# A change to a kernel

A Trainium2 kernel in Tile. Each change is traced through the code before it is run; then its result is given, and at the end why.

## The inputs

From the reference program:

~~~python
D_MODEL = 2048
BATCH = 1
SEQ = 256
DEPTH = 1
GRID_W = 64
CTX_LEN = 256
NORM_EPS = 1e-6
RW_HEADS = 16
RW_HEAD_DIM = 64
RW_WIDTH = RW_HEADS * RW_HEAD_DIM
RW_DECAY_RANK = 96
RW_ICLR_RANK = 96
RW_GATE_RANK = 64
RW_GN_EPS = 64e-5
RW_COLS = 3 * RW_WIDTH + 2 * RW_DECAY_RANK + 2 * RW_ICLR_RANK + RW_GATE_RANK
RW_SPLITS = (RW_WIDTH, 2 * RW_WIDTH, 3 * RW_WIDTH, 3 * RW_WIDTH + 2 * RW_DECAY_RANK,
             3 * RW_WIDTH + 2 * RW_DECAY_RANK + 2 * RW_ICLR_RANK)
GDN_HEADS = 8
GDN_HEAD_DIM = 128
GDN_WIDTH = GDN_HEADS * GDN_HEAD_DIM
GDN_CONV = 5
GDN_CHUNK = 64
GDN_CONV_COLS = 3 * GDN_WIDTH
GDN_AB_COLS = 4 * GDN_HEADS
GATE_COLS = 2 * D_MODEL
IN_SPLITS = (RW_COLS, RW_COLS + GDN_CONV_COLS, RW_COLS + GDN_CONV_COLS + GDN_WIDTH,
             RW_COLS + GDN_CONV_COLS + GDN_WIDTH + GDN_AB_COLS)
N_IN = IN_SPLITS[-1] + GATE_COLS
FFN_HIDDEN = -(-8 * D_MODEL // (3 * 256)) * 256
kernel_name = 'hybrid_rwkv7_gdn_dit_block'
~~~

The reference program's inputs, by name, type and shape:

~~~text
x: float32 [1, 256, 2048]
c: float32 [1, 2048]
ctx: float32 [1, 256, 2048]
c_ctx: float32 [2048]
w_ada: float32 [1, 2048, 12288]
b_ada: float32 [1, 12288]
norm1_w: float32 [1, 2048]
w_in: float32 [1, 2048, 11744]
rw_mu: float32 [1, 3520]
rw_w0: float32 [1, 2, 1024]
rw_w2: float32 [1, 2, 96, 1024]
rw_a0: float32 [1, 2, 1024]
rw_a2: float32 [1, 2, 96, 1024]
rw_g2: float32 [1, 64, 1024]
rw_k_k: float32 [1, 1024]
rw_k_a: float32 [1, 1024]
rw_r_k: float32 [1, 16, 64]
rw_ln_w: float32 [1, 1024]
rw_ln_b: float32 [1, 1024]
gdn_conv_w: float32 [1, 5, 3072]
gdn_a_log: float32 [1, 2, 8]
gdn_dt_bias: float32 [1, 2, 8]
gdn_norm_w: float32 [1, 128]
merge_p_a: float32 [1, 1024, 2048]
merge_p_b: float32 [1, 1024, 2048]
w_out: float32 [1, 2048, 2048]
norm2_w: float32 [1, 2048]
ffn_w_gate_up: float32 [1, 2048, 11264]
ffn_w_down: float32 [1, 5632, 2048]
final_norm_w: float32 [2048]
~~~

## The kernel

This version passes the check below. Parts that the changes do not touch are left out, as marked.

~~~python
import itertools
from contextlib import ExitStack
import numpy as np
import concourse.bacc as bacc
import concourse.bass as bass
import concourse.tile as tile
from concourse import mybir
from concourse.bass_utils import run_bass_kernel_spmd
F32 = mybir.dt.float32
F32R = mybir.dt.float32r
AF = mybir.ActivationFunctionType
ALU = mybir.AluOpType
PSUM = bass.MemoryType.PSUM
DRAM = bass.MemoryType.DRAM
P = 128
D = 2048
KT = D // P
T = 256
HID = 5632
NH = HID // P
NPAIR = 8
NGH = 8
DECAY = 0.6065306597126334
GATES_A, GATES_B = (6, 2, 3, 3, 0, 1, 4, 3), (2, 2, 0, 1, 0, 2, 10, 1)
RANK = dict(cast=-94, lowrank=-64, prepare=59, grams=34, inverse=-56, values=6, scan=-39, begin=196, head_scan=145, head_inverse=100, head_grams=123, decays=137, tokens=77, features=120, gate_out=137, lowrank_out=105, row_tile=486)
LAT = dict(dma=2.04, hop=0.255, own=0.092, grp=32, cg=4, turn=0.17)
LNEXP = "natural_log_exp_and_others"
SIGM = "sigmoid_and_others"
UNIT = 64 * 64 + 64
_C = {}
# ... lines 31 to 36 left out
NC_COLS = _n
_P = {}
# ... lines 39 to 44 left out
NP_COLS = _n
def const_array():
    c = np.zeros((P, NC_COLS), np.float32)
    def put(name, a):
        lo, hi = _C[name]
        c[:, lo:hi] = np.asarray(a, np.float32).reshape(P, hi - lo)
# ... lines 51 to 58 left out
    same = (i % 16)[:, None] == np.arange(16)[None]
# ... lines 60 to 70 left out
class Places:
    def __init__(self, pool, arena, *tags):
        self.pool, self.slots, at = pool, {}, 0
        for tag, n, bufs in tags:
            self.slots[tag] = itertools.cycle([arena[:, at + n * i:at + n * i + n] for i in range(bufs)])
            at += n * bufs
    def tile(self, shape, dtype, tag=None, name=None, bufs=1):
        tag = tag or name
        if tag not in self.slots:
            return self.pool.tile(shape, dtype, tag=tag, name=name, bufs=bufs)
        t = next(self.slots[tag])[:, :int(np.prod(shape[1:]))]
        ax = "abcd"[:len(shape) - 1]
        return t.rearrange(f"p ({' '.join(ax)}) -> p {' '.join(ax)}", **dict(zip(ax, shape[1:])))
HOP = LAT['hop']
class Op:
    def __init__(self, lane, cost, call, kind=None):
        self.lane, self.cost, self.call, self.kind = lane, cost, call, kind
class Lane:
    def __init__(self, engine, fixed, each, own, psum=0.0):
        self.engine, self.fixed, self.each, self.own, self.psum = engine, fixed, each, own, psum
# ... lines 91 to 119 left out
def slow(op):
    op.cost += 1.3
    return op
def quad(ops):
    for o in ops:
        o.cost *= 0.5
    return ops
class Loads:
    def __init__(self, queue):
        self.queue, self.free = queue, 0.0
    def __call__(self, out, src, slow=1.0):
        self.queue.dma_start(out, src)
        cost = int(np.prod(out.shape)) * 4 / 360e3 * slow
        self.free = max(self.free, weave.now) + cost
        return self.free + LAT["dma"] - weave.now
class Banks:
    def __init__(self, pool, tag, n):
        self.pool, self.tag, self.free = pool, tag, [0.0] * n
    def tile(self):
        return self.pool.tile([P, 512], F32, tag=self.tag, name=self.tag)
class Weave:
    def __init__(self):
        self.work, self.free, self.done, self.now, self.kind = [], {}, {}, 0.0, "split"
    def add(self, rank, gen, at=None):
        now = self.now
        w = [rank, gen, None, now if at is None else at, None, None]
        self.work.append(w)
        self.step(w, None)
        self.now = now
# ... lines 149 to 163 left out
    def there(self, w):
        x = w[5]
        if isinstance(x, tuple) and isinstance(x[0], Banks):
            return len(x[0].free) >= len(x)
        return bool(x.free) if isinstance(x, Banks) else x in self.done
    def take(self, w):
        x = w[5]
        w[5] = None
        if isinstance(x, tuple) and isinstance(x[0], Banks):
            w[3] = max([w[3]] + [b.free.pop(0) for b in x])
            return [b.tile() for b in x]
        if isinstance(x, Banks):
            w[3] = max(w[3], x.free.pop(0))
            return x.tile()
        w[3] = max(w[3], self.done[x] + HOP)
    def ready(self, *name):
        self.done[name] = self.now
    def release(self, banks):
        banks.free.append(self.now)
# ... lines 183 to 223 left out
def emit(ctx: ExitStack, tc, A, out, dbg=None):
    nc = tc.nc
    V, S, G, Q = nc.vector, nc.scalar, nc.gpsimd, nc.sync
    E = nc.tensor
# ... lines 228 to 233 left out
    cst = ent(tc.tile_pool(name="cst", bufs=1))
    wp = ent(tc.tile_pool(name="wp", bufs=2))
    pmm = ent(tc.tile_pool(name="pmm", bufs=3, space=PSUM))
    pa = ent(tc.tile_pool(name="pa", bufs=2, space=PSUM))
    pi = ent(tc.tile_pool(name="pi", bufs=1, space=PSUM))
    psq = ent(tc.tile_pool(name="psq", bufs=2, space=PSUM))
    dpool = ent(tc.tile_pool(name="dpool", bufs=1, space=DRAM))
    C = cst.tile([P, NC_COLS], F32, name="C")
    Q.dma_start(C, A["consts"])
    PR = cst.tile([P, NP_COLS], F32, name="PR")
    Q.dma_start(PR, A["prm"])
    def c_(name):
        return C[:, _C[name][0]:_C[name][1]]
    def p_(name, i=None, rows=P):
        lo, hi = _P[name]
        if i is None:
            return PR[:rows, lo:hi]
        return PR[:rows, lo + i:lo + i + 1]
# ... lines 252 to 260 left out
    def pst(pool, tag, shape=None):
        return pool.tile([P, 512], F32, tag=tag, name=tag)
    mod = cst.tile([P, 96], F32, name="mod")
    NMU = 29
    om = cst.tile([P, NMU], F32, name="om")
    mq = cst.tile([P, NMU, 4], F32, name="mq")
    mc = cst.tile([P, NMU, 2], F32, name="mc")
# ... lines 268 to 273 left out
    omka = cst.tile([P, 8], F32, name="omka")
    V.tensor_scalar(omka, p_("ka"), -1.0, 1.0, ALU.mult, ALU.add)
    scanm = cst.tile([P, 512], mybir.dt.bfloat16, name="scanm")
    V.memset(scanm, 1.0)
    zero = cst.tile([P, 130], F32, name="zero")
# ... lines 279 to 282 left out
    def load_w(src, M, nk, kchunk=8, ks=0):
# ... lines 284 to 286 left out
        for k0, k1 in zip([ks] + ends, ends):
# ... lines 288 to 290 left out
            raw = wpool[-1].tile([P, 8, P], F32, tag="wraw", name="wraw", bufs=1) if len(wpool) > 1 and piece % 4 == 3 else \
                wp.tile([P, 8, P], F32, tag="wraw", name="wraw", bufs=3)
            hi, lo = (pool.tile([P, 8, P], F32R, tag=t, name=t, bufs=2) for t in ("whi", "wlo"))
# ... lines 294 to 301 left out
    def gemm(ps, wt, X, n, first=True, last=True):
        Xh, Xl = X
        for i, (k, hi, lo) in enumerate(wt):
            E.matmul(ps, hi, Xh[:, k, :n], start=first and i == 0, stop=False)
            E.matmul(ps, hi, Xl[:, k, :n], start=False, stop=False)
            E.matmul(ps, lo, Xh[:, k, :n], start=False, stop=last and i == len(wt) - 1)
    def split(hi, lo, src):
        S.copy(hi, src)
        V.tensor_sub(lo, src, hi.bitcast(F32))
    hx_ctx = ExitStack()
    hx = hx_ctx.enter_context(tc.tile_pool(name="hx", bufs=1, side="right"))
    H2 = (hx.tile([P, KT, 2, T], F32R, name="hxh"), hx.tile([P, KT, 2, T], F32R, name="hxl"))
    HX = tuple(t.rearrange("p k a t -> p k (a t)") for t in H2)
    def rms_scale(pool, parts, n, name, keep=False):
        ps = pst(pa, "pa")
        for i, sq in enumerate(parts):
            E.matmul(ps[:, :n], ones, sq, start=i == 0, stop=i == len(parts) - 1)
        r = pool.tile([P, n], F32, tag=name, name=name)
        S.activation(r, ps[:, :n], AF.Ln, bias=eps, scale=1.0 / D)
        if keep:
            two = pst(psq, "s")
            S.activation(two[:, :n], r, AF.Exp, scale=-0.5)
        S.activation(r, r, AF.Exp, scale=-0.5)
        return (two[:, :n], r) if keep else r
    def square_sum(pool, src, acc, first):
        sq = pool.tile([P, T], F32, tag="sq", name="sq", bufs=3)
        S.activation(acc if first else sq, src, AF.Square)
        return sq
    ck = cst.tile([P, KT, 2], F32, name="ck")
    Q.dma_start(ck, A["ck"])
    S.activation(ck, ck, AF.Silu)
    scr = [dpool.tile([2 * 8 * 2 * UNIT], F32, name=f"scr{i}") for i in range(2)]
    tscr = [dpool.tile([2 * 8 * 2 * UNIT], F32, name=f"tscr{i}") for i in range(2)]
    NE = 8
    with tc.tile_pool(name="p0", bufs=1) as p0, \
            tc.manual_schedule(engines={mybir.EngineType.PE, mybir.EngineType.DVE, mybir.EngineType.Activation,
                                        mybir.EngineType.SP}):
        modc = p0.tile([P, 32], F32, name="modc")
        xt = p0.tile([P, KT, T], F32, name="xt")
        ct = p0.tile([P, KT, T], F32, name="ct")
        ckr = p0.tile([P, KT, 2, 16], F32, name="ckr")
        low = [pst(pi, "pi"), pst(pmm, "mm"), pst(psq, "s"), pst(psq, "s"), pst(pmm, "mm"), pst(pa, "pa")]
        LOWS = ((0, P, 512), (P, P, 512), (2 * P, P, 512), (3 * P, 96, 512), (480, P, 512), (608, P, T))
        NL = 736
        aws, lws = {}, {}
        def load_ada(e, c):
            w = aws[e, c] = p0.tile([P, 4, 4, P], F32, tag="aw", name="aw", bufs=6)
            Q.dma_start(w, A["ada_first"][e, :, 4 * c:4 * c + 4])
        def load_low(e):
            lws[e] = [wp.tile([P, 8, P], F32, tag="wraw", name="wraw", bufs=3).rearrange("p k m -> p (k m)")[:, :NL]
                      for _ in range(2)]
            for k in range(2):
                Q.dma_start(lws[e][k], A["w_low"][e, :, k])
# ... lines 355 to 361 left out
        ps = pst(pa, "pa")
        for k in range(KT):
            sq = p0.tile([P, 2, T], F32, tag="sq", name="sq", bufs=4)
# ... lines 365 to 368 left out
        rs = p0.tile([P, 2, T], F32, name="rs")
        S.preload_act_table_set(LNEXP)
        V.tensor_copy(rs.rearrange("p a t -> p (a t)"), ps)
        ps = pst(pa, "pa")
        E.matmul(ps, ones, rs.rearrange("p a t -> p (a t)"), start=True, stop=True)
        S.activation(rs.rearrange("p a t -> p (a t)"), ps, AF.Ln, bias=eps, scale=1.0 / (32 * D))
        S.activation(rs, rs, AF.Exp, scale=-0.5)
        s1 = p0.tile([P, 2, 16], F32, name="s1")
        def ada_part(ps, e, c):
            for i in range(4):
                k = 4 * c + i
                for g in range(4):
                    E.matmul(ps[32 * g:32 * g + 32, 0:P], ckr[:, k].rearrange("p a b -> p (a b)"), aws[e, c][:, i, g],
                             start=k == 0, stop=k == KT - 1)
        def rows_of(e, ps, between):
            rows = p0.tile([P, 2, T], F32, tag="sq", name="rows", bufs=4)[:, 0, 0:P]
# ... lines 385 to 402 left out
        def low_split(e):
            res = []
            for k in range(2):
                pool = p0 if e % 2 else wp
                hi, lo = (pool.tile([P, 8, P] if pool is wp else [P, NL], F32R, tag=f"{t}{k}" if pool is p0 else t, name=t,
                                    bufs=1 if pool is p0 else 2) for t in ("whi", "wlo"))
                if pool is wp:
                    hi, lo = (t.rearrange("p k m -> p (k m)")[:, :NL] for t in (hi, lo))
                S.copy(hi, lws[e][k])
                V.tensor_sub(lo, lws[e][k], hi.bitcast(F32))
                res.append((hi, lo))
            return res
        def low_products(e, w):
            for ps, (o, m, n) in zip(low, LOWS):
                for k in range(2):
                    gemm(ps[:m, :n], [(2 * e + k, w[k][0][:, o:o + m], w[k][1][:, o:o + m])], HX, n,
                         e == 0 and k == 0, e == NE - 1 and k == 1)
                yield
        TILES = ((0, 0, 0, 0), (1, 1, 1, 1), (1, 1, 1, 1), (0, 2, 1, 1), (0, 1, 2, 1),
                 (0, 2, 1, 1), (0, 1, 2, 1), (0, 1, 1, 1), (0, 2, 1, 1))
        before = None
# ... lines 424 to 445 left out
    def shift(ps, M, j, dst, ctx_part=True):
# ... lines 447 to 450 left out
        def add(o, i, sc):
            return v.scalar_tensor_tensor(o, i, sc, o, ALU.mult, ALU.add)
# ... lines 453 to 459 left out
    def blocks(t, n):
        a = t[0:16]
        return bass.AP(a.tensor, a.offset, [[1040, n], [64, 16], [1, 16]])
    def unit_rows(t, h, u0, nu):
        a = t[0:16]
        return bass.AP(a.tensor, a.offset + (2 * u0 + h) * UNIT, [[64, 64], [2 * UNIT, nu], [1, 64]])
    def invert(pool, Lt, parts, nu, which, full, fill):
        h2 = nu // 2
        late = 0.0 if nu == 16 else 1.2
        sl, tl = scr[which], tscr[which]
        T0 = pool.tile([P, nu, 64], F32, tag="iv0", name="T0")
        Tx = pool.tile([P, nu, 64], F32, tag="ivx", name="Tx", bufs=2)
        us = (slice(0, h2), slice(h2, nu))
        flip = T0[:, us[0]]
        for h in range(2):
# ... lines 475 to 478 left out
            for u0, ap in parts(h, 1):
                w = dq(unit_rows(sl, h, h2 + u0, ap.shape[1]), ap, 2)
        yield w + late
        nb = nu * 8
        xt = pool.tile([P, 512], F32, tag="XT", name="XT")
        X, TT = (xt[:, i:i + 256].rearrange("p (a b) -> p a b", a=16) for i in (0, 256))
        w = dq(X[:nb], blocks(sl, nb), 2)
        yield fill.memset(TT, 0.0)
        yield fill.memset(xt[:, 256::17], 1.0)
        yield w + late
        prod = pool.tile([P, 64], F32, tag="prod", name="prod")
        for j in range(15):
            n, m = 15 - j, j + 1
            pr = prod[:nb, :n * m].rearrange("p (i c) -> p i c", c=m)
            yield v.tensor_mul(pr, X[:nb, j + 1:, j:j + 1].to_broadcast([nb, n, m]),
                               TT[:nb, j:j + 1, :m].to_broadcast([nb, n, m]))
            yield v.tensor_add(TT[:nb, j + 1:, :m], TT[:nb, j + 1:, :m], pr)
        yield dq(blocks(tl, nb), TT[:nb], 2)
        for h in range(2):
            r = slice(64 * h, 64 * h + 64)
            dq(T0[r, us[0]], unit_rows(tl, h, 0, h2), 2)
            w = dq(Tx[r, us[1]], unit_rows(tl, h, h2, h2), 2)
        yield w + late
        yield v.transpose(Tx[:, us[0]], T0[:, us[0]])
        yield v.transpose(T0[:, us[1]], Tx[:, us[1]])
        def N_(h, u):
            return T0[64 * h:64 * h + 64, u, :]
        def Nt_(h, u):
            return Tx[64 * h:64 * h + 64, u, :]
        fours = [(h, u, 32 * b, slice(64 * h + 32 * b, 64 * h + 32 * b + 32)) for u in range(nu) for h in range(2) for b in range(2)]
        Qm = xt[:, :16 * nu].rearrange("p (u c) -> p u c", c=16)
        ps = yield pib
        pv = ps[:, 0:32 * nu].rearrange("p (k u c) -> p k u c", k=2, c=16)
        yield [e.matmul(pv[r, 0, u], Lt(h, u)[b:b + 32, b:b + 32], T0[r, u, b + 16 * (u // h2):b + 16 * (u // h2) + 16],
                        start=True, stop=True) for h, u, b, r in fours]
        for d in range(2):
            yield v.scalar_tensor_tensor(Qm[:, us[d]], pv[:, 0, us[d]], low16[:, d:d + 1],
                                         eye16[:, d].unsqueeze(1).to_broadcast([P, h2, 16]), ALU.mult, ALU.add)
        if nu == 16:
            yield [e.matmul(pv[64 * h:64 * h + 64, 1, u], Tx[64 * h:64 * h + 64, u, :], Qm[64 * h:64 * h + 64, u, :],
                            start=True, stop=True) for u in range(nu) for h in range(2)]
        else:
            yield [e.matmul(pv[r, 1, u], Tx[r, u, b:b + 32], Qm[r, u, :], start=True, stop=True) for h, u, b, r in fours]
        for h in range(2):
            yield [(s.copy if h else v.tensor_copy)(T0[r, us[d], b + 16 * d:b + 16 * d + 16], pv[r, 1, us[d]])
                   for d in range(2) for b in (0, 32) for r in (slice(64 * h + b, 64 * h + b + 32),)]
        weave.release(pib)
        yield v.transpose(Tx, T0)
        quads = []
        for i in range(h2):
            for h in range(2):
                for d in range(2):
                    src, dst = 2 * h + d, 2 * h + 1 - d
                    quads.append((i, h, h2 * d + i, slice(32 * src, 32 * src + 32), slice(32 * dst, 32 * dst + 32),
                                  slice(32 * d, 32 * d + 32), slice(32 - 32 * d, 64 - 32 * d)))
        def out(t, d, h, ps, low):
            rows = slice(64 * h + 32 * d, 64 * h + 32 * d + 32) if low else slice(64 * h + 32 - 32 * d, 64 * h + 64 - 32 * d)
            cols = slice(32 - 32 * d, 64 - 32 * d) if low else slice(32 * d, 32 * d + 32)
            return (s.copy if h else v.tensor_copy)(t[rows, us[d], cols],
                                                    ps[rows, 0:32 * h2].rearrange("p (i c) -> p i c", c=32))
        ps = yield pib
        yield [e.matmul(ps[dst, 32 * i:32 * i + 32], Lt(h, u)[cs, cd], T0[src, u, cs], start=True, stop=True)
               for i, h, u, src, dst, cs, cd in quads]
        qo = pool.tile([P, h2, 32], F32, tag="ivo", name="qo")
        yield v.tensor_copy(qo, ps[:, 0:32 * h2].rearrange("p (i c) -> p i c", c=32))
        if full:
            yield [e.matmul(ps[src, 32 * i:32 * i + 32], qo[dst, i, :], Tx[dst, u, cd], start=True, stop=True)
                   for i, h, u, src, dst, cs, cd in quads]
            for h in range(2):
                yield [out(Tx, d, h, ps, True) for d in range(2)]
            weave.release(pib)
            ps = yield pib
        yield [e.matmul(ps[dst, 32 * i:32 * i + 32], Tx[dst, u, cd], qo[dst, i, :], start=True, stop=True)
               for i, h, u, src, dst, cs, cd in quads]
        for h in range(2):
            yield [out(T0, d, h, ps, False) for d in range(2)]
        weave.release(pib)
        return N_, Nt_, Tx
    oad = dpool.tile([8, P, T], F32, name="oad")
    abd = dpool.tile([4, 32, P], F32, name="abd")
    gtok = cst.tile([P, 4, 16], F32, name="gtok")
    btok = cst.tile([P, 4, 16], F32, name="btok")
    gct = cst.tile([P, 4, 16], F32, name="gct")
    grow = dpool.tile([2, 16, 512], F32, name="grow")
    egc = cst.tile([P, 4, 16], F32, name="egc")
    eta = cst.tile([P, 4, 16], F32, name="eta")
    egl = cst.tile([P, 4, 16], F32, name="egl")
    sgd_ = dpool.tile([8, P, 4, 512], F32, name="sgd_")
    arp = ent(tc.tile_pool(name="arp", bufs=1))
    arena = arp.tile([P, 9544], F32, name="arena")
# ... lines 569 to 572 left out
    rs = rk_ctx.enter_context(tc.tile_pool(name="rs", bufs=1, reuse_waits="tile"))
    def c3(t):
        return t.rearrange("p (c t) -> p c t", t=64)
    rpool = rs
    rs = Places(rs, arena, *rplaces)
    half = (slice(0, 64), slice(64, 128))
    pr = [{} for _ in range(NPAIR)]
    def turn(src, g0, ng, put):
        ps = yield pab
        yield [e.transpose(ps[:, P * g:P * g + P], src[:, P * (g0 + g):P * (g0 + g) + P], ident) for g in range(ng)]
        for j in range(2):
            yield [put(j, i, ps[half[i], 0:P * ng].rearrange("p (g k) -> p g k", k=P)[:, :, 64 * j:64 * j + 64])
                   for i in range(2)]
        weave.release(pab)
# ... lines 587 to 589 left out
    sgd = rs.tile([64, T], F32, tag="sgd", name="sgd")
    def lowrank_out(p, j, ps, so):
        yield s.activation(so, ps, AF.Sigmoid, bias=p_("w0" if j < 2 else "a0", 8 * (j % 2) + p))
        weave.release(psb)
        yield s.dma_start(sgd_[p, :, j], so)
        yield 2.5
        if j == 3:
            weave.ready("lowrank", p)
    def lowrank():
        yield s.preload_act_table_set(SIGM)
        lin = rs.tile([P, 2, 8, 2, 64], F32, tag="KB", name="lin", bufs=2).rearrange("p a b c d -> p (a b c d)")[:96].rearrange("p (j t) -> p j t", j=4)
        raw = rs.tile([P, 4, 64], F32, tag="Y", name="raw").rearrange("p a b -> p (a b)")[:64]
        ab = rs.tile([P, 512], F32, tag="XT", name="ab")[:32]
# ... lines 603 to 612 left out
        out = [rs.tile([P, 8, 2, 64], F32, tag=f"VX{i}", name="lo").rearrange("p a b c -> p (a b c)") for i in range(2)]
        out = [t[:, n:n + 512] for t in out for n in (0, 512)]
        for p in range(NPAIR):
# ... lines 616 to 620 left out
            if p % 2 == 0:
                w = wp.tile([P, 8, P], F32, tag="wraw", name="wraw", bufs=3)
# ... lines 623 to 627 left out
    def prepare(p):
# ... lines 629 to 631 left out
        k = rs.tile([P, 512], F32, tag="k", name="k")
# ... lines 633 to 636 left out
        r = rs.tile([P, T], F32, tag="r", name="r")
# ... lines 638 to 643 left out
        kk = rs.tile([P, 512], F32, tag="kkn", name="kkn")
        yield s.activation(kk, k, AF.Square, scale=p_("kk", p))
        ps = yield pab
        yield e.matmul(ps, bd64, kk, start=True, stop=True)
        inv = rs.tile([P, 512], F32, tag="t1", name="inv")
        yield s.activation(inv, ps, AF.Ln, bias=eps)
        weave.release(pab)
        yield s.activation(inv, inv, AF.Exp, scale=-0.5)
        yield v.scalar_tensor_tensor(kk, k, p_("kk", p), inv, ALU.mult, ALU.mult)
        for d in range(2):
            if p:
                yield "grams", p - 1, d
            sg = rs.tile([P, 512], F32, tag="sg", name="sg")
            dq(sg, sgd_[p, :, d, :])
            ic = rs.tile([P, 512], F32, tag="ic", name="ic", bufs=2)
            yield dq(ic, sgd_[p, :, 2 + d, :])
            cs = sg
            ei = rs.tile([P, 8, 65], F32, tag="ei", name="ei")
# ... lines 662 to 670 left out
            en = rs.tile([P, 512], F32, tag="t1", name="en")
            yield s.activation(en, cs, AF.Exp, scale=DECAY)
            if not d:
# ... lines 674 to 677 left out
                o["et"] = et = rs.tile([P, 16], F32, tag="et", name="et", bufs=3)
                o["LT"] = rs.tile([P, 2, 8, 64], F32, tag="LT", name="LT", bufs=2)
            yield v.tensor_copy(et[:, 8 * d:8 * d + 8].unsqueeze(2), end)
            la = o["la", d] = rs.tile([P, 4, 2, P], F32, tag=f"LAl{d}", name="LAl", bufs=3)
            lc = o["lc", d] = rs.tile([P, 4, 2, 64], F32, tag=f"LAc{d}", name="LAc", bufs=3)
# ... lines 683 to 686 left out
            kd = rs.tile([P, 512], F32, tag=f"kd{d}", name="kd")
            yield v.tensor_scalar(kd, ic, p_("ka", p), omka[:, p:p + 1], ALU.mult, ALU.add)
            yield v.tensor_mul(kd, kd, k)
            if d == 0:
                if p > 2:
                    yield "out", p - 3
                o["kb"] = kb = rs.tile([P, T], F32, tag="bon", name="bon", bufs=3)
# ... lines 694 to 705 left out
    def grams(p, d):
# ... lines 707 to 709 left out
        def m4(a, b, rows):
            return rmask[rows, d, a:b].unsqueeze(1).to_broadcast([64 if rows != slice(0, P) else P, 4, b - a])
        p1, p2 = yield pab, pab
# ... lines 713 to 721 left out
        p1, p2 = yield pab, pab
        yield quad([e.matmul(ps[h if src is ic else half[1 - j], P * c:P * c + P], src[h, 64 * c:64 * c + 64], la[h, c, j, :],
                             start=True, stop=True) for c in range(4) for ps, src in ((p1, ic), (p2, kt)) for j, h in enumerate(half)])
        pv = p1.rearrange("p (c t) -> p c t", t=P)
        yield v.tensor_mul(LT[:, d, 0:4, :], pv[:, :, 0:64], m4(0, 64, slice(0, P)))
        weave.ready("LT", p, d)
        pw = p2.rearrange("p (c t) -> p c t", t=P)
        for j in range(2):
            h = half[1 - j]
            yield v.tensor_mul(la[h, :, j, :], pw[h], m4(0, P, h))
        weave.release(pab)
        if d == 0:
            o["Pm"] = rs.tile([P, 2, 4, 64], F32, tag="Pm", name="Pm", bufs=3)
        yield v.tensor_mul(o["Pm"][:, d], pv[:, :, 64:P], m4(64, P, slice(0, P)))
        weave.release(pab)
        if d == 0:
            if p > 1:
                yield "scan", p - 2
            o["KB"] = rs.tile([P, 2, 8, 2, 64], F32, tag="KB", name="KB", bufs=2)
        else:
            yield "grams", p, 0
        KB = o["KB"]
        yield from turn(ic, 0, 4, lambda j, i, w: s.copy(KB[half[j], d, i::2, j, :], w))
        yield from turn(kt, 0, 4, lambda j, i, w: s.copy(KB[half[1 - j], d, i::2, j, :], w))
        weave.ready("grams", p, d)
    def inverse(p):
# ... lines 748 to 752 left out
        LT = o["LT"]
        N, _, _ = yield from invert(rs, lambda h, u: LT[64 * h:64 * h + 64, u // 8, u % 8, :],
                                    lambda h, d: [(0, LT[64 * h:64 * h + 64, d])], 16, p % 2, False, g)
        for d in range(2):
            yield "grams", p, d
        KB, Pm = o["KB"], o["Pm"]
        p0, p1 = yield pab, pab
        pm = yield pib
        ops = []
        pairs = [(d, c) for d in range(2) for c in range(8)]
        for i, (d, c) in enumerate(pairs):
            ops += [e.matmul((p0, p1)[d][half[1 - j], 64 * c:64 * c + 64], N(j, 8 * d + c), KB[half[j], d, c, j, :],
                             start=True, stop=True) for j in range(2)]
            if i % 2:
                dm, m = divmod(i // 2, 4)
                ops += [e.matmul(pm[half[j], T * dm + 64 * m:T * dm + 64 * m + 64], N(j, 8 * dm + m), Pm[half[j], dm, m, :],
                                 start=True, stop=True) for j in range(2)]
        yield quad(ops)
        for d, ps in enumerate((p0, p1)):
            yield [s.copy(KB[half[j], d, :, j, :], c3(ps[half[1 - j]])) for j in range(2)]
            weave.release(pab)
        yield v.tensor_copy(Pm.rearrange("p d c k -> p (d c k)"), pm)
        weave.release(pib)
        weave.ready("inverse", p)
    def values(p):
        o = pr[p]
        yield "vgemm", p
        o["v"] = val = rs.tile([P, 512], F32, tag="v", name="v")
# ... lines 781 to 784 left out
        ps = yield pab
# ... lines 786 to 789 left out
    def scan(p):
# ... lines 791 to 794 left out
        VX = []
        for i, g0 in enumerate((2, 0)):
            vx = rs.tile([P, 8, 2, 64], F32, tag=f"VX{i}", name="VX")
            yield from turn(o["v"], g0, 2, lambda j, i, w: s.copy(
                vx.rearrange("p (d c) s k -> p d c s k", d=2)[half[1 - j], :, i::2, j, :],
                w.unsqueeze(1).to_broadcast([64, 2, 2, 64])))
            VX.append(vx)
        weave.ready("turned", p)
        yield "inverse", p
        for d in range(2):
            yield "grams", p, d
        LAl, LAc, KB, Pm, et = [o["la", d] for d in range(2)], [o["lc", d] for d in range(2)], o["KB"], o["Pm"], o["et"]
        Y = rs.tile([P, 4, 64], F32, tag="Y", name="Y")
        for n in range(8):
# ... lines 809 to 862 left out
        g2 = rs.tile([P, P], F32, tag="gate", name="g2")[:64]
        Q.dma_start(g2, A["g2"][:, P * p:P * p + P])
        ps = yield pab
        yield e.matmul(ps[:, T:], g2, sgd, start=True, stop=True)
        gate = rs.tile([P, T], F32, tag="y3", name="gate")
# ... lines 868 to 870 left out
        y2 = rs.tile([P, T], F32, tag="y2", name="y2")
# ... lines 872 to 875 left out
        yield s.activation(y2, y2, AF.Exp, scale=-0.5)
# ... lines 877 to 884 left out
    gts_ = dpool.tile([40, P, T], F32, name="gts_")
    gate_next = iter(range(40))
    def gate_out(pool, j, ps):
        g = pool.tile([P, T], F32, tag="gt", name="gt")
        yield s.copy(g, ps[:, :T])
        weave.release(mmb)
        Q.dma_start(gts_[j], g)
    def cast(src, i):
        raws = []
        for c in range(2):
            raw = wp.tile([P, 8, P], F32, tag="wraw", name="wraw", bufs=3)
            raws.append((raw, weave.now + dq(raw, src[:, 8 * c:8 * c + 8, :])))
        for c, (raw, at) in enumerate(raws):
# ... lines 898 to 900 left out
            hi, lo = (wp.tile([P, 8, P], F32R, tag=t, name=t) for t in ("whi", "wlo"))
# ... lines 902 to 922 left out
        def choose():
            for i, (what, p, need) in enumerate(todo):
                if need is None or weave.done.get(need, 1e9) <= weave.now:
                    return todo.pop(i)[:2]
        def source(what, p):
            return A["w128"][48 + p if what == "g" else 3 * p + "kvr".index(what) if what in "kvr" else 24 + 3 * p + "KVQ".index(what)]
# ... lines 929 to 968 left out
    class Shared:
        def __init__(self):
            self.arena = Places(None, arena, *gplaces)
        def tile(self, shape, dtype, tag=None, name=None, bufs=1):
            tag = tag or name
            if tag not in shared:
                return self.arena.tile(shape, dtype, tag=tag, name=name)
            own, n, bufs = shared[tag]
            t = rpool.tile(first[own], F32, tag=own, name=name, bufs=bufs)
            if len(first[own]) > 2:
                ax = "abcd"[:len(first[own]) - 1]
                t = t.rearrange(f"p {' '.join(ax)} -> p ({' '.join(ax)})")
            ax = "abcd"[:len(shape) - 1]
            t = t[:, :int(np.prod(shape[1:]))]
            return t.rearrange(f"p ({' '.join(ax)}) -> p {' '.join(ax)}", **dict(zip(ax, shape[1:])))
    gs = Shared()
    hd = [{} for _ in range(NGH)]
    nbtok = cst.tile([P, 4, 16], F32, name="nbtok")
    al = cst.tile([P, 1], F32, name="al")
    ob = gs.tile([P, 8, T], F32, name="ob")
    gorder = ([2, 3, 0, 1], [3, 2, 1, 0])
    TF = []
    def begin():
# ... lines 992 to 994 left out
        l2s = gs.tile([P, 512], F32, tag="l2s", name="sc")
        sp, bet, t0, t1 = (l2s[:, i:i + P] for i in range(0, 512, P))
        t2 = gs.tile([P, 512], F32, tag="row", name="t2")[:, 0:P]
        yield dq(sp, abd.rearrange("b r t -> (b r) t"))
        yield s.activation(bet, sp, AF.Sigmoid)
        yield s.activation(sp, sp, AF.Identity, bias=p_("dtb"))
        yield s.preload_act_table_set(LNEXP)
        yield s.activation(t0, sp, AF.Abs)
        yield s.activation(t0, t0, AF.Exp, scale=-1.0)
# ... lines 1004 to 1020 left out
        ps = yield pab
        yield [e.transpose(ps[:, P * i:P * i + P], t, ident) for i, t in enumerate((sp, bet, t0, t1))]
        pv = ps.rearrange("p (a b c) -> p a b c", a=4, b=4)
# ... lines 1024 to 1042 left out
        for i in range(2):
            tf = gs.tile([P, 8, P], F32, name=f"TF{i}")
# ... lines 1045 to 1050 left out
        pv = ps[:, 0:T * n].rearrange("p (s t) -> p s t", s=n)
# ... lines 1052 to 1060 left out
    def l2n(t, n, scale=1.0):
        sq = gs.tile([P, 512], F32, tag="l2s", name="l2s")
        yield s.activation(sq[:, :n], t[:, :n], AF.Square)
        ps = yield pab
        yield e.matmul(ps[:, :n], ones, sq[:, :n], start=True, stop=True)
        yield s.activation(sq[:, :n], ps[:, :n], AF.Ln, bias=eps)
        weave.release(pab)
        yield s.activation(sq[:, :n], sq[:, :n], AF.Exp, scale=-0.5)
        yield v.scalar_tensor_tensor(t[:, :n], t[:, :n], scale, sq[:, :n], ALU.mult, ALU.mult)
    def features(h):
# ... lines 1071 to 1077 left out
        kvq = gs.tile([P, 1280], F32, tag="kvq", name="kvq")
# ... lines 1079 to 1087 left out
    def tokens(h):
# ... lines 1089 to 1094 left out
        o["keg"] = keg = gs.tile([P, 2, 4, P], F32, tag="keg", name="keg")
        o["kta"] = kta = gs.tile([P, 2, 4, P], F32, tag="kta", name="kta")
        o["vt"] = vt = gs.tile([P, 4, P], F32, tag="vt", name="gvt")
        ps = yield pab
        yield [e.transpose(ps[:, P * b:P * b + P], o["v"][:, P * b:P * b + P], ident) for b in range(4)]
        yield s.copy(vt.rearrange("p b c -> p (b c)"), ps)
        weave.release(pab)
        ps = yield pab
        yield [e.transpose(ps[:, P * b:P * b + P], o["k"][:, P * b:P * b + P], ident) for b in range(4)]
        p4 = ps.rearrange("p (b c) -> p b c", b=4)
        for d in range(2):
            col = 8 * d + h
            yield v.tensor_mul(keg[:, d], p4, egc[:, :, col:col + 1].to_broadcast([P, 4, P]))
            yield v.tensor_mul(kta[:, d], p4, eta[:, :, col:col + 1].to_broadcast([P, 4, P]))
        weave.release(pab)
        weave.ready("tok", h)
    def decays(h):
        o = hd[h]
        yield ("scalars",)
        if h:
            yield "gram", h - 1
        o["Ed"] = Ed = []
        for d in range(2):
            col = 8 * d + h
            row = gs.tile([P, 4, P], F32, tag="row", name="row")
            yield dq(row.rearrange("p b t -> p (b t)"), grow[d, 8 * d + h, :].partition_broadcast(P))
            ed = gs.tile([P, 4, P], F32, tag=f"Ed{d}", name="Ed")
            yield g.tensor_sub(ed, row, gct[:, :, col:col + 1].to_broadcast([P, 4, P]))
            yield v.tensor_tensor(ed, ed, past[:, d].unsqueeze(1).to_broadcast([P, 4, P]), ALU.min)
            yield s.activation(ed.rearrange("p b c -> p (b c)"), ed.rearrange("p b c -> p (b c)"), AF.Exp)
            Ed.append(ed)
            if d == 0:
                first = gs.tile([P, T], F32, tag="eq", name="eq")
                yield s.activation(first, row[:, 0:2].rearrange("p b c -> p (b c)"), AF.Exp)
        yield "feat", h
        yield "scan", NPAIR - 1 if h else NPAIR - 2
        if h > 1:
            yield "gscan", h - 2
        o["Qe"] = gs.tile([P, 2, T], F32, tag="Qe", name="Qe")
        yield v.tensor_mul(o["Qe"][:, 0], o["q"], first)
        eq = row[:, 0:2].rearrange("p b c -> p (b c)")
        yield s.activation(eq, eq, AF.Exp)
        yield v.tensor_mul(o["Qe"][:, 1], o["q"], eq)
        weave.ready("decay", h)
    def head_grams(h):
# ... lines 1140 to 1144 left out
        o["LT"] = LT = gs.tile([P, 8, P], F32, tag="LTg", name="LT")
        o["PT"] = PT = gs.tile([P, 2, 2, P], F32, tag=f"PT{h % 2}", name="PT")
# ... lines 1147 to 1160 left out
    def head_inverse(h):
# ... lines 1162 to 1168 left out
        LT = o["LT"]
        N64, T64, T64f = yield from invert(gs, lambda hh, u: LT[64 * hh:64 * hh + 64, u, 64 * hh:64 * hh + 64],
                                           lambda hh, d: [(0, LT[64 * hh:64 * hh + 64, 4 * d:4 * d + 4, 64 * hh:64 * hh + 64])],
                                           8, h % 2, True, v)
        yield ("places",)
        if h > 1:
            yield "gscan", h - 2
        o["tf"] = tf = TF[h % 2]
        for hh in range(2):
            r_ = slice(64 * hh, 64 * hh + 64)
            yield s.copy(tf[r_, :, r_], T64f[r_])
        ps = yield pib
        yield [f for b in range(4) for f in
               (e.matmul(ps[64:128, 64 * b:64 * b + 64], LT[0:64, b, 64:128], N64(0, b), start=True, stop=True),
                e.matmul(ps[0:64, 64 * b:64 * b + 64], LT[64:128, 4 + b, 0:64], N64(1, 4 + b), start=True, stop=True))]
        q3 = gs.tile([P, 4, 64], F32, tag="q3", name="q3")
        yield v.tensor_copy(q3.rearrange("p b c -> p (b c)"), ps[:, 0:T])
        yield [f for b in range(4) for f in
               (e.matmul(ps[0:64, T + 64 * b:T + 64 * b + 64], q3[64:128, b, :], T64(1, b), start=True, stop=True),
                e.matmul(ps[64:128, T + 64 * b:T + 64 * b + 64], q3[0:64, b, :], T64(0, 4 + b), start=True, stop=True))]
        yield s.copy(tf[0:64, 0:4, 64:128], c3(ps[0:64, T:]))
        yield s.copy(tf[64:128, 4:8, 0:64], c3(ps[64:128, T:]))
        weave.release(pib)
        weave.ready("inv", h)
    def head_scan(h):
# ... lines 1194 to 1198 left out
        else:
            yield "out", NPAIR - 1
        tf, keg, kta, vt, Qe, PT = (o[n] for n in ("tf", "keg", "kta", "vt", "Qe", "PT"))
        NW = gs.tile([P, 2, 4, P], F32, tag="NW", name="NW")
        for d in range(2):
            ps = yield psb
            yield [e.matmul(ps[:, P * b:P * b + P], keg[:, d, b, :], tf[:, 4 * d + b, :], start=True, stop=True) for b in range(4)]
            yield s.activation(NW[:, d].rearrange("p b c -> p (b c)"), ps, AF.Identity, scale=-1.0)
# ... lines 1207 to 1209 left out
        O = gs.tile([P, 2, P], F32, tag="O", name="O")
        St = None
        for n in range(4):
            bs = (gorder[0][n], gorder[1][n])
            ps = yield psb
            yield [e.matmul(ps[:, P * d:P * d + P], tf[:, 4 * d + bs[d], :], vt[:, bs[d], :], start=True, stop=n == 0) if i == 0 else
                   e.matmul(ps[:, P * d:P * d + P], NW[:, d, bs[d], :], St[:, d, :], start=False, stop=True)
                   for d in range(2) for i in range(1 + (n > 0))]
            Vn = gs.tile([P, 2, P], F32, tag="Vn", name="Vn")
            for d in range(2):
                yield v.tensor_scalar_mul(Vn[:, d, :], ps[:, P * d:P * d + P], btok[:, bs[d], 8 * d + h:8 * d + h + 1])
            weave.release(psb)
            if n < 3:
                ps = yield psb
                yield [e.matmul(ps[:, P * d:P * d + P], kta[:, d, bs[d], :], Vn[:, d, :], start=True, stop=True) for d in range(2)]
                Sn = gs.tile([P, 2, P], F32, tag=f"St{n % 2}", name="St")
                for d in range(2):
                    if n:
                        yield v.scalar_tensor_tensor(Sn[:, d, :], St[:, d, :], egl[:, bs[d], 8 * d + h:8 * d + h + 1],
                                                     ps[:, P * d:P * d + P], ALU.mult, ALU.add)
                    else:
                        yield v.tensor_copy(Sn[:, d, :], ps[:, P * d:P * d + P])
                weave.release(psb)
            if n >= 2:
                ps = yield psb
                yield [e.matmul(ps[:, P * d:P * d + P], a, b, start=i == 0, stop=i == 1) for d in range(2) for i, (a, b) in
                       enumerate(((St[:, d, :], Qe[:, d, P * bs[d]:P * bs[d] + P]), (Vn[:, d, :], PT[:, d, bs[d], :])))]
                for d in range(2):
                    y = O[:, bs[d], :]
                    if n == 2:
                        yield s.copy(y, ps[:, P * d:P * d + P])
                    else:
                        yield v.tensor_add(y, ps[:, P * d:P * d + P], y)
                weave.release(psb)
            if n < 3:
                St = Sn
        weave.ready("gscan", h)
        Of = O.rearrange("p b c -> p (b c)")
        y2 = gs.tile([P, T], F32, tag="gy2", name="gy2")
        yield s.activation(y2, Of, AF.Square)
        ps = yield psb
        yield e.matmul(ps[:, :T], ones, y2, start=True, stop=True)
        yield s.activation(y2, ps[:, :T], AF.Ln, bias=eps, scale=1.0 / P)
        weave.release(psb)
        yield s.activation(y2, y2, AF.Exp, scale=-0.5)
# ... lines 1255 to 1259 left out
    def ada_rest():
        yield ("places",)
        yield "out", NPAIR - 1
        kb = [gs.tile([P, 2, 1024], F32, tag="aw", name="aw") for _ in range(2)]
        acc, ws = kb[0][:, 0], [kb[0][:, 1], kb[1][:, 0], kb[1][:, 1]]
        arow = gs.tile([P, T], F32, tag="arow", name="arow")
# ... lines 1266 to 1301 left out
    def merge_rows():
        for n in ("gram", "tok", "decay"):
            yield n, NGH - 1
        Q.dma_start(rows, oad.rearrange("k p t -> p k t"))
# ... lines 1306 to 1328 left out
    adp = ad_ctx.enter_context(tc.tile_pool(name="adp", bufs=1, reuse_waits="tile"))
    def scale2():
        def total(b, acc):
            ps = pst(pa, "pa")
            for j in range(4):
                E.matmul(ps[32 * j:32 * j + 32, 0:T], ones[:, 0:32], acc[:, T * j:T * j + T], start=True, stop=True)
            arow = adp.tile([P, T], F32, tag="arow", name="arow")
            V.tensor_copy(arow, ps[:, 0:T])
            for q in range(2):
                E.transpose(ps[:, T + P * q:T + P * q + P], arow[:, P * q:P * q + P], ident)
            for q in range(2):
                o = slice(32 + 8 * b + q, 40 + 8 * b, 2)
                V.tensor_add(mod[:, o], ps[:, T + P * q:T + P * q + P:32], p_("bada")[:, o])
        for b in (4, 5):
            acc = adp.tile([P, 1024], F32, tag="acc", name="acc", bufs=2)
            for k in range(KT):
                w = adp.tile([P, 1024], F32, tag="aw", name="aw", bufs=3)
# ... lines 1346 to 1353 left out
    more = more_ctx.enter_context(tc.tile_pool(name="more", bufs=1, reuse_waits="tile"))
    scale_next = scale2()
    gates_ctx = ExitStack()
    gp = gates_ctx.enter_context(tc.tile_pool(name="gp", bufs=1, reuse_waits="tile", side="right"))
    PA = gp.tile([P, KT, T], F32, name="PA")
    Oa = (gp.tile([P, 8, T], F32R, name="oah"), gp.tile([P, 8, T], F32R, name="oal"))
    for i in range(0, 8, 2):
        split(Oa[0][:, i:i + 2, :], Oa[1][:, i:i + 2, :], rows[:, i:i + 2, :])
    gts = gp.tile([P, 32, T], F32, name="gts")
# ... lines 1363 to 1367 left out
        ps = pst(pmm, "mm")
# ... lines 1369 to 1376 left out
    x1 = x1p.tile([P, KT, T], F32, name="x1")
    ssum = x1p.tile([P, T], F32, name="ssum")
# ... lines 1379 to 1382 left out
    mp = m_ctx.enter_context(tc.tile_pool(name="mp", bufs=1, reuse_waits="tile"))
    M = (mp.tile([P, KT, T], F32R, name="mh"), mp.tile([P, KT, T], F32R, name="ml"))
    for j in range(KT):
        ps = pst(pmm, "mm")
        gemm(ps[:, 0:T], load_w(A["pb"][j], P, 8), Oa, T)
        m = x1p.tile([P, T], F32, tag="m", name="m")
# ... lines 1389 to 1394 left out
    zap = ent(tc.tile_pool(name="zap", bufs=1, reuse_waits="tile", side="right"))
    W4 = zap.tile([P, 2, 4, KT, P], F32R, tag="za", name="w4")
    w4, coming = [], []
    tc.keep_in_program_order(S.preload_act_table_set(LNEXP))
    for j in range(KT):
        ps = pst(pmm, "mm")
# ... lines 1401 to 1407 left out
        if j % 3 == 1 and j < 12:
            for c in range(2):
                raw = zap.tile([P, 8, P], F32, tag="wr", name="wr", bufs=2)
# ... lines 1411 to 1424 left out
    with tc.tile_pool(name="fp", bufs=1, reuse_waits="tile") as fp:
        Hf = (fp.tile([P, KT, T], F32R, name="hfh"), fp.tile([P, KT, T], F32R, name="hfl"))
        s2 = x1p.tile([P, 16], F32, name="s2")
        V.scalar_tensor_tensor(s2, mod[:, 64:80], 1.0, p_("n2"), ALU.add, ALU.mult)
        for k in range(KT):
            hb = x1p.tile([P, T], F32, tag="hb", name="hb")
# ... lines 1431 to 1434 left out
        p4 = [pst(pmm, "mm") for _ in range(2)]
# ... lines 1436 to 1439 left out
        Z = (zap.tile([P, 2, 32, T], F32R, tag="za", name="za"), fp.tile([P, 2, NH - 32, T], F32R, name="zb"))
        cb = x1p.tile([P, 4, 512], F32, name="cb")
        Q.dma_start(cb, A["cvec"].partition_broadcast(P).rearrange("p (a d) -> p a d", a=4))
        graw = x1p.tile([P, 16, 4], F32, name="graw")
        for j in range(NH):
# ... lines 1445 to 1450 left out
            g = fp.tile([P, T], F32, tag="g", name="g", bufs=2)
# ... lines 1452 to 1456 left out
            if 2 <= j < 34:
                for a in range(2):
                    c = (j - 2) // 2
                    i = 2 * (j % 2) + a
                    w = fp.tile([P, 512], F32, tag="aw", name="aw", bufs=3)
# ... lines 1462 to 1483 left out
def layouts(x, c, ctx, c_ctx, w_ada, b_ada, norm1_w, w_in, rw_mu, rw_w0, rw_w2, rw_a0, rw_a2,
# ... lines 1485 to 1488 left out
    def tok(a):
        return np.ascontiguousarray(np.asarray(a, f).T.reshape(KT, P, T).transpose(1, 0, 2))
    def cols(w, idx, m=P):
        w = np.asarray(w, f)
        K = w.shape[0]
        out = np.empty((len(idx), P, K // P, m), f)
        for i, s in enumerate(idx):
            out[i] = w[:, s:s + m].reshape(K // P, P, m).transpose(1, 0, 2)
        return out
    def pp(a):
        return np.asarray(a, f).reshape(-1, P).T
    A = {}
    A["consts"] = const_array()
    prm = np.zeros((P, NP_COLS), f)
    def put(name, a):
        lo, hi = _P[name]
        a = np.asarray(a, f)
        prm[:a.shape[0], lo:hi] = a
# ... lines 1507 to 1523 left out
    for name, a in (("alog", gdn_a_log), ("dtb", gdn_dt_bias)):
        put(name, np.tile(np.pad(np.asarray(a[0], f).reshape(16, 1), ((0, 16), (0, 0))), (4, 1)))
# ... lines 1526 to 1559 left out
def kernel(**inputs):
    arrays = layouts(**{k: np.asarray(v) for k, v in inputs.items()})
    nc = bacc.Bacc("TRN2", target_bir_lowering=False, num_devices=1, dynamic_dma_scratch_size=1024)
    A = {k: nc.dram_tensor(k, a.shape, F32, kind="ExternalInput").ap() for k, a in arrays.items()}
    out = nc.dram_tensor("out", (P, KT, T), F32, kind="ExternalOutput").ap()
    with tile.TileContext(nc, schedule_with_timeline_sim=True) as tc, ExitStack() as ctx:
        emit(ctx, tc, A, out)
    r = run_bass_kernel_spmd(nc, [arrays], core_ids=[0])
    o = r.results[0]["out"]
    return np.ascontiguousarray(o.transpose(1, 0, 2).reshape(D, T).T).reshape(1, T, D)
~~~

## The check

Each version is built for the chip and then run in the instruction-level simulator with its race detector on. The run must end, and the outputs must be finite and agree with the reference within bounds. A version can fail by a data race, a semaphore race, a deadlock, NaN or inf, wrong values, a read of memory that it has not written, or a refusal by the build. The simulator fills memory that was never written with NaN and refuses most reads of bytes that still belong to an earlier tile. Tile gives a tile its slot at its first write; tiles of one tag take their slots in the order in which the code first writes them, while other ready work may be reordered; a deadlock over slots is found when the kernel is built.

## Change 1, to the kernel above

~~~diff
--- before.py
+++ after.py
@@ -514,11 +514,7 @@
         for d in range(2):
             yield v.scalar_tensor_tensor(Qm[:, us[d]], pv[:, 0, us[d]], low16[:, d:d + 1],
                                          eye16[:, d].unsqueeze(1).to_broadcast([P, h2, 16]), ALU.mult, ALU.add)
-        if nu == 16:
-            yield [e.matmul(pv[64 * h:64 * h + 64, 1, u], Tx[64 * h:64 * h + 64, u, :], Qm[64 * h:64 * h + 64, u, :],
-                            start=True, stop=True) for u in range(nu) for h in range(2)]
-        else:
-            yield [e.matmul(pv[r, 1, u], Tx[r, u, b:b + 32], Qm[r, u, :], start=True, stop=True) for h, u, b, r in fours]
+        yield [e.matmul(pv[r, 1, u], Tx[r, u, b:b + 32], Qm[r, u, :], start=True, stop=True) for h, u, b, r in fours]
         for h in range(2):
             yield [(s.copy if h else v.tensor_copy)(T0[r, us[d], b + 16 * d:b + 16 * d + 16], pv[r, 1, us[d]])
                    for d in range(2) for b in (0, 32) for r in (slice(64 * h + b, 64 * h + b + 32),)]
@@ -758,18 +754,21 @@
         KB, Pm = o["KB"], o["Pm"]
         p0, p1 = yield pab, pab
         pm = yield pib
-        ops = []
-        pairs = [(d, c) for d in range(2) for c in range(8)]
-        for i, (d, c) in enumerate(pairs):
-            ops += [e.matmul((p0, p1)[d][half[1 - j], 64 * c:64 * c + 64], N(j, 8 * d + c), KB[half[j], d, c, j, :],
-                             start=True, stop=True) for j in range(2)]
-            if i % 2:
-                dm, m = divmod(i // 2, 4)
-                ops += [e.matmul(pm[half[j], T * dm + 64 * m:T * dm + 64 * m + 64], N(j, 8 * dm + m), Pm[half[j], dm, m, :],
-                                 start=True, stop=True) for j in range(2)]
-        yield quad(ops)
+        cross, along = [], []
+        for d in range(2):
+            for c in range(8):
+                far = not d or c < 4
+                (cross if far else along).extend(
+                    e.matmul((p0, p1)[d][half[1 - j if far else j], 64 * c:64 * c + 64], N(j, 8 * d + c), KB[half[j], d, c, j, :],
+                             start=True, stop=True) for j in range(2))
+        for d in range(2):
+            for m in range(4):
+                along += [e.matmul(pm[half[j], T * d + 64 * m:T * d + 64 * m + 64], N(j, 8 * d + m), Pm[half[j], d, m, :],
+                                   start=True, stop=True) for j in range(2)]
+        yield quad([o for i in range(0, 24, 2) for o in cross[i:i + 2] + along[i:i + 2]])
         for d, ps in enumerate((p0, p1)):
-            yield [s.copy(KB[half[j], d, :, j, :], c3(ps[half[1 - j]])) for j in range(2)]
+            for a, b, far in (((0, 8, 1),), ((0, 4, 1), (4, 8, 0)))[d]:
+                yield [s.copy(KB[half[j], d, a:b, j, :], c3(ps[half[1 - j if far else j], 64 * a:64 * b])) for j in range(2)]
             weave.release(pab)
         yield v.tensor_copy(Pm.rearrange("p d c k -> p (d c k)"), pm)
         weave.release(pib)
@@ -1104,8 +1103,9 @@
         p4 = ps.rearrange("p (b c) -> p b c", b=4)
         for d in range(2):
             col = 8 * d + h
-            yield v.tensor_mul(keg[:, d], p4, egc[:, :, col:col + 1].to_broadcast([P, 4, P]))
-            yield v.tensor_mul(kta[:, d], p4, eta[:, :, col:col + 1].to_broadcast([P, 4, P]))
+            late, soon = (slice(0, 4 - d), slice(d, 4))
+            yield v.tensor_mul(keg[:, d, late], p4[:, late], egc[:, late, col:col + 1].to_broadcast([P, 4 - d, P]))
+            yield v.tensor_mul(kta[:, d, soon], p4[:, soon], eta[:, soon, col:col + 1].to_broadcast([P, 4 - d, P]))
         weave.release(pab)
         weave.ready("tok", h)
     def decays(h):
@@ -1199,11 +1199,12 @@
         else:
             yield "out", NPAIR - 1
         tf, keg, kta, vt, Qe, PT = (o[n] for n in ("tf", "keg", "kta", "vt", "Qe", "PT"))
-        NW = gs.tile([P, 2, 4, P], F32, tag="NW", name="NW")
+        NW = gs.tile([P, 2, 3, P], F32, tag="NW", name="NW")
         for d in range(2):
             ps = yield psb
-            yield [e.matmul(ps[:, P * b:P * b + P], keg[:, d, b, :], tf[:, 4 * d + b, :], start=True, stop=True) for b in range(4)]
-            yield s.activation(NW[:, d].rearrange("p b c -> p (b c)"), ps, AF.Identity, scale=-1.0)
+            yield [e.matmul(ps[:, P * i:P * i + P], keg[:, d, b, :], tf[:, 4 * d + b, :], start=True, stop=True)
+                   for i, b in enumerate(gorder[d][1:])]
+            yield s.activation(NW[:, d].rearrange("p b c -> p (b c)"), ps[:, :3 * P], AF.Identity, scale=-1.0)
             weave.release(psb)
         if h:
             yield "gout", h - 1
@@ -1213,7 +1214,7 @@
             bs = (gorder[0][n], gorder[1][n])
             ps = yield psb
             yield [e.matmul(ps[:, P * d:P * d + P], tf[:, 4 * d + bs[d], :], vt[:, bs[d], :], start=True, stop=n == 0) if i == 0 else
-                   e.matmul(ps[:, P * d:P * d + P], NW[:, d, bs[d], :], St[:, d, :], start=False, stop=True)
+                   e.matmul(ps[:, P * d:P * d + P], NW[:, d, n - 1, :], St[:, d, :], start=False, stop=True)
                    for d in range(2) for i in range(1 + (n > 0))]
             Vn = gs.tile([P, 2, P], F32, tag="Vn", name="Vn")
             for d in range(2):
~~~

### Trace

1. The diff in order.
 - `invert`: for nu=16 the second matmul pass into `pv[..., 1, ...]` changes from 64-row operands to the 32-row `fours` form. It touches `Tx`, `Qm` and the `pib` bank.
 - `inverse`: the matmuls into `p0`, `p1` and `pm` are split into `cross` and `along`. Direction 1, c≥4 now lands in `half[j]` of `p1`, and the order is interleaved. The copies back to `KB` are split to match.
 - `tokens`: the d=1 writes of `keg` and `kta` shrink to three blocks each.
 - `head_scan`: `NW` becomes `[P, 2, 3, P]`, is filled in `gorder[d][1:]` order, and is read at `n - 1`.

2. `invert`, shapes. `fours` runs u in 0..15, h in 0..1, b in 0..1, which is 64 matmuls. `pv` is 2×16×16 = 512 columns, one bank. For u=0, h=0, b=0: `Tx[0:32, 0, 0:32]` with `Qm[0:32, 0, :]` gives 32×16 into `pv[0:32, 1, 0]`. For u=15, h=1, b=1: rows 96:128, columns 32:64 of `Tx`, out `pv[96:128, 1, 15]`. All 128 partitions and 16 units get written before the T0 copies read `pv[r, 1, us[d]]`.

3. Does the 32-row form compute the same number? The old form contracted all 64 rows, so it agrees only if the cross-32 blocks of `Tx` are zero. `Tx` comes from `unit_rows(tl, ...)`, and the only printed writer of `tl` is `blocks(tl, nb)`. That pattern steps 1040 = 16·64+16 elements, so it touches only the 16×16 diagonal blocks. The initial fill of `tscr` is not printed. If it is zero, as an inverse assembled from diagonal blocks needs, both forms agree. The nu=8 path already uses this same line on the same scratch buffers.

4. `invert`, row tiles: do different row tiles write one bank × quadrant? Each matmul contracts rows r and writes partitions r. The preceding pass into `pv[r, 0, u]` also contracts at 64h+b and writes r. Row tile equals column tile in both, so no quadrant receives two row tiles.

5. `inverse`, counts. `far` is true for d=0, c=0..7 (16 matmuls) and for d=1, c=0..3 (8), so `cross` has 24. `along` has 4·2 = 8 from d=1, c=4..7, plus 2·4·2 = 16 for `pm`, also 24. `range(0, 24, 2)` takes every element of both. The comprehension's `o` is local in Python 3, and the outer `o` was read before it anyway.

6. `inverse`, coverage of `p1`. For c=0, j=0 the output is `p1[64:128, 0:64]`; for j=1 it is `p1[0:64, 0:64]`. For c=7, j=0 it is `p1[0:64, 448:512]`; for j=1, `p1[64:128, 448:512]`. All 512 columns of both halves are written once. The copies for d=1 read `half[1 - j]` columns 0:256 into `KB[half[j], 1, 0:4, j]`, then `half[j]` columns 256:512 into `KB[half[j], 1, 4:8, j]`. `c3` gives four groups of 64 each time, matching the destination. d=0 keeps one eight-group copy from `half[1 - j]`. `KB` ends in the old layout, and each bank is released once, after its copies.

7. `inverse`, collision question: bank `p1`, partitions 0:64, now receives row tile 0 (c≥4, j=0) and row tile 1 (c<4, j=1). The Trainium skill's PSUM page says different row tiles writing one bank × quadrant together raise a collision. So the emission order matters.
 - i=0: cross d=0 c=0 into `p0`; along d=1 c=4 into `p1`.
 - i=6: cross d=0 c=3; along d=1 c=7, the last along write into `p1`.
 - i=8 to 14: cross d=0 c=4..7 into `p0`; the first four `pm` pairs.
 - i=16: cross d=1 c=0, the first cross write into `p1`. i=22: d=1 c=3.

8. Sixteen matmuls therefore separate the two groups. Eight of them are `pm` writes, `half[j]` from row tile j, which use the very array tiles (0,0) and (64,64) that the c≥4 matmuls used. The Trainium skill's tensor engine page states that matmuls start and complete in program order. A `pm` matmul must follow c=7 through its own tile, and the `p1` cross group starts after four such pairs. Each streams 64 columns, so the c=7 write is out long before c=0 begins. Elsewhere `p0` always takes `half[1 - j]` from row tile j, and `pm` always `half[j]` from row tile j. The two paired matmuls at each i hit different banks. No overlap is found, though no semaphore stands between the two `p1` groups.

9. Bits: every one of these matmuls has `start=True, stop=True`, and nothing accumulates. Clearing the bank's bits leaves earlier data intact, so columns 256:512 survive the later c<4 writes.

10. `tokens`. For d=0, `late` and `soon` are both 0:4. For d=1, `late` is 0:3 and `soon` is 1:4. Inputs, scalars and `to_broadcast([P, 4 - d, P])` all have three blocks. Each multiply keeps one PSUM input (`p4`) and one SBUF input, as VectorE allows. Left unwritten: `keg[:, 1, 3]` and `kta[:, 1, 0]`.

11. Are those read? `gorder[1]` is [3, 2, 1, 0]. NW reads `keg` at `gorder[1][1:]` = 2, 1, 0, so block 3 is untouched. `kta` is read under `if n < 3` at 3, 2, 1, so block 0 is untouched. For d=0, `keg` is read at 3, 0, 1 and `kta` at 2, 3, 0, all written. Parts of `head_grams` and `head_scan` are left out; the printed readers stay within the written blocks.

12. `NW`. Three matmuls per direction fill `ps` columns 0:384, and the activation reads exactly `ps[:, :3 * P]` into a 384-wide destination. The slot i=n−1 holds block `gorder[d][n]`. n=1, d=0: slot 0 is block 3, and `bs[0]` is 3. n=2, d=1: slot 1 is block 1, and `bs[1]` is 1. n=3, d=0: slot 2 is block 1, matching. At n=0 the range has length one, so index −1 never occurs. The smaller tile is a prefix of the arena slot or a view of a shared one, both cut to the product of its shape.

13. Weighing: no certain fault appears. The dropped blocks are exactly the first-step `keg` and last-step `kta` of the backward direction, plus NW's first step. The riskiest new access is the pair of row tiles writing the same half of `p1`; the ordering `cross[i:i + 2] + along[i:i + 2]`, with the c≥4 group first in `along` and d=1 last in `cross`, closes it. A detector demanding more than engine order there would flag a PSUM conflict. The forecast is a pass.

Verdict before the run: it passes the check (chance of passing: 82 in 100).

### Result

The version failed with a data race.

~~~text
PsumBankConflict: PSUM bank conflict (core 0): PE WRITE(pa_2623) and the earlier PE WRITE(pa_2623) both use PSUM bank 3, partitions 64-95, and nothing orders them: the earlier instruction is PE instruction #1588 and engine PE is only synchronized with PE instructions through #1559. PSUM collision: two Tensor Engine matmuls from different row tiles (stationary operands at SBUF partitions 64 and 0, tiling mode 64x64) write the same PSUM bank quadrant (partitions 64-127 and 64-127) without ordering. The PE array runs different row tiles of one tiling mode concurrently; on trn2 this is NRT error 1004 (PSUM_COLLISION) at 4 or more fp32 columns per matmul and silently wrong sums at 1-2 columns.
Prior Instruction I-2651 :  PE Matmult out=[dt.float32@pa_2623_set+33216:[[512, 64], [1, 64]]] in=[dt.float32@KB_2009_set+133056:[[2048, 64], [1, 64]], dt.float32@arena_1351_set+619528:[[9544, 64], [1, 64]]] start_tensor_calc=True stop_tensor_calc=True tile_size=(64, 64) tile_position=(64, 64) 
Current Instruction I-2671 :  PE Matmult out=[dt.float32@pa_2623_set+32768:[[512, 64], [1, 64]]] in=[dt.float32@KB_2009_set+1024:[[2048, 64], [1, 64]], dt.float32@arena_1351_set+8264:[[9544, 64], [1, 64]]] start_tensor_calc=True stop_tensor_calc=True tile_size=(64, 64) tile_position=(0, 64) 
~~~

## Trying a fix

The message sets two PE writes into partitions 64-95 of bank 3 against each other. A row of `pa_2623` is 512 elements. I-2651 writes offset 33216 = 64*512 + 448 from tile (64, 64): `along`, d=1, c=7, j=1. I-2671 writes 32768 = 64*512 from tile (0, 64): `cross`, d=1, c=0, j=0. `half[1 - j if far else j]` brought both row tiles into one half of `p1`. Step 7 names that hazard; step 8 dismisses it by queue order, yet PE had synchronized only through #1559. A repair must put another engine's wait between the groups. Copying the c≥4 result out of `p1` before the c<4 writes supplies it and keeps the 24/24 pairing; making all of `p1` cross would lose it. No other printed bank shows this slip.

~~~diff
--- before.py
+++ after.py
@@ -766,8 +766,11 @@
                 along += [e.matmul(pm[half[j], T * d + 64 * m:T * d + 64 * m + 64], N(j, 8 * d + m), Pm[half[j], d, m, :],
                                    start=True, stop=True) for j in range(2)]
-        yield quad([o for i in range(0, 24, 2) for o in cross[i:i + 2] + along[i:i + 2]])
+        mixed = [cross[i:i + 2] + along[i:i + 2] for i in range(0, 24, 2)]
+        yield quad([f for ops in mixed[:4] for f in ops])
+        yield [s.copy(KB[half[j], 1, 4:8, j, :], c3(p1[half[j], 256:512])) for j in range(2)]
+        yield quad([f for ops in mixed[4:] for f in ops])
         for d, ps in enumerate((p0, p1)):
-            for a, b, far in (((0, 8, 1),), ((0, 4, 1), (4, 8, 0)))[d]:
-                yield [s.copy(KB[half[j], d, a:b, j, :], c3(ps[half[1 - j if far else j], 64 * a:64 * b])) for j in range(2)]
+            n = 8 - 4 * d
+            yield [s.copy(KB[half[j], d, 0:n, j, :], c3(ps[half[1 - j], 0:64 * n])) for j in range(2)]
             weave.release(pab)
         yield v.tensor_copy(Pm.rearrange("p d c k -> p (d c k)"), pm)
~~~

The first four groups hold all eight c≥4 writes. Both scalar copies wait for them, and the later c<4 writes wait for the copies, because Tile serializes two engines on one bank even at disjoint columns. That gives the missing PE-to-PE order. The copied `KB` blocks are not read by the remaining matmuls, and no tile is added. What remains is risk in left-out weave code, or a numeric fault in the 32-row `invert` pass that the race hid. Chance of passing: 88 in 100.

The patched version passed the check.

The run confirms that the two scalar copies between the `p1` groups order them; the patched version was not run on a chip. The patch cures the fault and keeps the 24/24 pairing. The price is that the first c<4 write into `p1` must now wait for the c≥4 copies. The try's "must put another engine's wait" was too strict: writing all of `p1` with `half[1 - j]`, as in the passing kernel, needs no wait, though it loses the pairing. In the patched version the `invert`, `tokens` and `NW` hunks passed together with it, so that run tested none of them alone.

## Why change 1 failed

The deciding rule is on the Trainium skill's PSUM page and in the message: different row tiles of one tiling mode may not write one quadrant of a bank at once, and software must synchronize them. In the passing kernel every write into `p0` and `p1` used `half[1 - j]` and every write into `pm` used `half[j]`, so each half of a bank had one row tile and no wait was needed. The hazard is real on trn2. Whether these matmuls, with sixteen others between them, still overlap on a chip was not run.

The trace in hindsight. Step 7 found the two row tiles in one half of `p1` and cited the rule; step 8 let it go: "A `pm` matmul must follow c=7 through its own tile", "the c=7 write is out long before c=0 begins". That assumed issue distance and streaming time amount to ordering. In-order start and completion, as the Trainium skill's tensor engine page gives them, leave matmuls on different tiles free to overlap. The `yield quad(...)` of the failing version is one list, with no copy or other engine's step between the two `p1` groups, and step 8 itself noted "no semaphore stands between". Step 13 therefore had no ground for "closes it", though it named the possible PSUM conflict.

The counts in steps 5 to 8 stand: 24 and 24, sixteen between. Step 7 spelled out partitions 0:64, while the reported pair is its mirror in 64:128. The `invert`, `tokens` and `NW` edits remain in the patched version.

To carry over. When an edit changes which output half a row-tiled matmul writes, list the stationary start partition for every write into each bank and quadrant; writes there from two row tiles of one tiling mode need a wait or an explicit drain between them, and queue order with other matmuls in between does not supply one.
